# A change to a kernel

A Trainium2 kernel in raw Bass. Each change is traced through the code before it is run; then its result is given, and at the end why.

## The inputs

From the reference program:

~~~python
D_MODEL = 1024
BATCH = 1
SEQ = 1024
DEPTH = 1
DEC_BATCH = 8
DEC_SEQ = 4
PAST_LEN = 1024
PAGE_SIZE = 128
HEAD_DIM = 64
NSA_HEADS = 8
NSA_GROUPS = 2
NSA_HPG = NSA_HEADS // NSA_GROUPS
RET_HEADS = 4
RET_DK = 64
RET_DV = 64
MEM_HEADS = 4
N_MEM = 256
CMP_BLK = 32
CMP_STRIDE = 16
CMP_HID = 256
SLC_BLK = 64
N_SEL = 16
WINDOW = 512
Q_BLK = 128
RET_CHUNK = 128
N_EXPERTS = 32
TOP_K = 4
D_FF = 1024
SWIGLU_LIMIT = 7.0
SWIGLU_ALPHA = 1.702
MOE_BLK = 128
EPS = 1e-6
NEG = -1e30
BIG = 1e9
ROPE_BASE = 10000.0
SLC_RATIO = SLC_BLK // CMP_STRIDE
CMP_OVL = CMP_BLK // CMP_STRIDE - 1
NSA_Q_COLS = NSA_HEADS * HEAD_DIM
NSA_KV_COLS = 2 * NSA_GROUPS * HEAD_DIM
NSA_GATE_COLS = 3 * NSA_HEADS
RET_QK_COLS = RET_HEADS * RET_DK
RET_V_COLS = RET_HEADS * RET_DV
MEM_Q_COLS = MEM_HEADS * HEAD_DIM
SPLIT_SIZES = (NSA_Q_COLS, NSA_KV_COLS, NSA_KV_COLS, NSA_KV_COLS, NSA_GATE_COLS,
               RET_QK_COLS, RET_QK_COLS, RET_V_COLS, RET_V_COLS, MEM_Q_COLS)
~~~

The reference program's inputs, by name, type and shape:

~~~text
x_prompt: float32 [1, 1024, 1024]
x_sample: float32 [8, 4, 1024]
mem_prompt: float32 [1, 256, 1024]
cache_cmp_kv: float32 [1, 80, 128, 2, 2, 64]
cache_slc_kv: float32 [1, 80, 128, 2, 2, 64]
cache_win_kv: float32 [1, 8, 512, 2, 2, 64]
state_ret: float32 [1, 8, 4, 64, 64]
cache_mem_kv: float32 [1, 8, 256, 2, 4, 64]
page_table: int32 [8, 8]
norm1_g: float32 [1, 1024]
w_in: float32 [1, 1024, 2584]
q_norm_g: float32 [1, 64]
k_norm_cmp_g: float32 [1, 64]
k_norm_slc_g: float32 [1, 64]
k_norm_win_g: float32 [1, 64]
cmp_pe_k: float32 [1, 32, 64]
cmp_w1_k: float32 [1, 2048, 256]
cmp_w2_k: float32 [1, 256, 64]
cmp_pe_v: float32 [1, 32, 64]
cmp_w1_v: float32 [1, 2048, 256]
cmp_w2_v: float32 [1, 256, 64]
ret_norm_g: float32 [1, 64]
mem_norm_g: float32 [1, 1024]
w_mem_kv: float32 [1, 1024, 512]
mem_q_norm_g: float32 [1, 64]
mem_k_norm_g: float32 [1, 64]
w_out: float32 [1, 1024, 1024]
norm2_g: float32 [1, 1024]
w_router: float32 [1, 1024, 32]
b_router: float32 [1, 32]
w_up: float32 [1, 32, 1024, 2048]
b_up: float32 [1, 32, 2048]
w_down: float32 [1, 32, 1024, 1024]
b_down: float32 [1, 32, 1024]
~~~

## The kernel

This version passes the check below. Parts that the changes do not touch are left out, as marked.

~~~python
import concourse.bass as bass
from concourse import mybir
from contextlib import ExitStack
ALU = mybir.AluOpType
ACT = mybir.ActivationFunctionType
AX = mybir.AxisListType
F32 = mybir.dt.float32
BF16 = mybir.dt.bfloat16
I32 = mybir.dt.int32
P = 128
D = 1024
KC = D // P
S = 1024
PT = S // P
DB, QS = 8, 4
SR = DB * QS
T = S + SR
# ... lines 18 to 26 left out
NCMP = 63
HID = 256
# ... lines 29 to 46 left out
def shape_tables():
# ... lines 48 to 54 left out
    cend = np.arange(NCMP) * 16 + 31
# ... lines 56 to 62 left out
    pos[:SR, PT] = S + np.arange(SR) % QS
# ... lines 64 to 137 left out
SRC = [(8, 1), (0, 4), (4, 4)]
# ... lines 139 to 158 left out
def phase_project(nc, k):
# ... lines 160 to 162 left out
    SL = [(0, 512), (512, 512), (1024, 512), (1536, 512), (2048, 368), (2416, 168)]
# ... lines 164 to 166 left out
    with ExitStack() as ctx:
        sb = lambda n, s, d=F32: ctx.enter_context(nc.sbuf_tensor(n, s, d))
        ps = lambda n, s, d=F32: ctx.enter_context(nc.psum_tensor(n, s, d))
        sem = k.sem
# ... lines 171 to 193 left out
        s_w = [sem(f"w_in_loaded{n}") for n in range(len(SL) + 1)]
# ... lines 195 to 204 left out
        s_out = [sem(f"z_stored{j}") for j in range(2)]
# ... lines 206 to 217 left out
        def _(sp):
# ... lines 219 to 222 left out
            wv = i["w_in"][0].rearrange("(c p) n -> p c n", p=P)
            def load_w(n):
                c0, cn = SL[n]
                sp.dma_start(w[:, :, c0:c0 + cn], wv[:, :, c0:c0 + cn]).then_inc(s_w[n], 16)
            load_x(0)
            for j in range(4):
                sp.dma_start(w[:, 2 * j:2 * j + 2, 0:512], wv[:, 2 * j:2 * j + 2, 0:512]).then_inc(s_w0[j], 16)
# ... lines 230 to 244 left out
            for t in range(NA):
# ... lines 246 to 251 left out
                if t == NT - 1:
                    sp.wait_ge(s_zmm, zs(NT - 1) + 1)
                    sp.dma_start(wm, i["w_mem_kv"][0].rearrange("(c p) n -> p c n", p=P)).then_inc(s_w[len(SL)], 16)
# ... lines 255 to 289 left out
            k.z_stored = [(s_out[t % 2], stored(t)) for t in (NA - 2, NA - 1)]
# ... lines 291 to 312 left out
        def _(pe):
# ... lines 314 to 322 left out
            def project(t):
                R = rows(t)
                pe.wait_ge(s_xnT, 2 * t + (2 if t else 1))
                for n, (c0, cn) in enumerate(slices(t)):
                    s = zs(t) + n
                    if t == 0 and n:
                        pe.wait_ge(s_w[n], 16)
                    if t == NT and n == 0:
                        pe.wait_ge(s_w[len(SL)], 16)
# ... lines 332 to 609 left out
                        state = Rbd[pair][own, own]
                        ins = nc.vector.scalar_tensor_tensor(out=state, in0=state, scalar=C[own, at["decay"]][:, pair:pair + 1],
                                                             in1=oR[own, 256 + 64 * pair:320 + 64 * pair], op0=ALU.mult, op1=ALU.add)
                ins.then_inc(s_R, 1)
            nc.vector.memset(hss[:], 1.0).then_inc(s_one, 1)
            nc.vector.memset(Rbd[0], 0.0)
            nc.vector.memset(Rbd[1], 0.0).then_inc(s_R, 1)
            dve.wait_ge(s_gt, 1)
            link(nc.vector.tensor_copy(gx[:, 0, :], oR[:, 0:KC]))
            pre(0)
            normed_columns(0)
            for t in range(NA):
                if t == 1:
                    dve.wait_ge(s_c, 16 * 11)
                    nc.vector.tensor_scalar(gq[:], gq[:], HD ** -0.5, None, ALU.mult).then_inc(s_g0, 1)
                if t + 1 < NA and ahead(t + 1):
                    pre(t + 1)
                if t >= 1:
                    norm(t - 1)
                if t + 1 < NA:
                    if not ahead(t + 1):
                        pre(t + 1)
                    normed_columns(t + 1)
                if 1 <= t <= PT:
                    retention(t - 1)
            norm(NA - 1)
def phase_compress(nc, k):
    i, o, at, C, B = k.i, k.o, k.at, k.C, k.B
    SEQ = [("T", 0, 0), ("T", 0, 1), ("M", 0, 0), ("M", 0, 1), ("T", 1, 0), ("S", 0, 0), ("T", 1, 1), ("N", 0, 0),
           ("S", 0, 1), ("M", 1, 0), ("T", 2, 0), ("S", 1, 0), ("M", 1, 1), ("T", 2, 1), ("N", 1, 0), ("S", 1, 1),
           ("M", 2, 0), ("S", 2, 0), ("M", 2, 1), ("N", 2, 0), ("S", 2, 1)]
    with ExitStack() as ctx:
        sb = lambda n, s, d=F32: ctx.enter_context(nc.sbuf_tensor(n, s, d))
        ps = lambda n, s, d=F32: ctx.enter_context(nc.psum_tensor(n, s, d))
        sem = k.sem
        xT = [sb(f"x2T{j}", [P, 4, G, 512]) for j in range(2)]
        rest_w = sb("weight_rest", [P, 4, HID])
        w1 = [[k.key_w[0][:, jj] for jj in range(8)] + [k.key_w[1][:, jj] for jj in range(5)] + [k.buT[:, 0:HID], k.buT[:, HID:2 * HID], k.bdT[:]],
              [k.value_w[jj % 2][:, jj // 2] for jj in range(12)] + [rest_w[:, jj] for jj in range(4)]]
        w2 = sb("w2", [P, 2, 2, HD])
        pe_c, gkc = k.pe_c, k.gkc
        bias = sb("cbias", [P, 4])
        hid = k.hid[:, 0:2 * 2 * 504].rearrange("p (a b n) -> p a b n", a=2, b=2)
        x2_of = [[k.hid.rearrange("p (t a x) -> p t a x", t=4, a=4)], k.x2, k.x2]
        of_v = xT[1][:].rearrange("p b g n -> p (b g n)")
        of_k = xT[0][:].rearrange("p b g n -> p (b g n)")
        qx = of_k[:, 1024 + NT * 256:1536 + NT * 256].rearrange("p (i b n) -> p i b n", i=2, b=DB)
        sTm = of_k[:SR, 1536 + NT * 256:1536 + NT * 256 + 4 * SR].rearrange("p (h n) -> p h n", h=4)
        vz = of_v[:SR, 1024:3072].rearrange("p (h b d) -> p h b d", h=4, b=DB)
        st = of_v[:, 3072:4096].rearrange("p (i b d) -> p i b d", i=2, b=DB)
        silu = xT[0][:].rearrange("p b g n -> p (b g n)")[:, 1024:1024 + NT * 256].rearrange("p (t x) -> p t x", t=NT)
        sq_r, ms, gain = sb("ret_sq", [P, 256]), sb("ret_ms", [P, NT * 4]), sb("ret_gain", [P, HD])
        share = sb("one_32nd", [P, 1])
        dram_state = lambda ap: ap[0].rearrange("b (i a) d e -> (a d) i b e", a=2)
        raw, sq, rt = sb("kc_raw", [P, 252]), sb("kc_sq", [P, 252]), sb("kc_rt", [P, 252])
        tp = [ps(f"ctp{j}", [P, 4, P]) for j in range(3)]
        acc = [ps(f"cacc{j}", [P, 512]) for j in range(2)]
        ret_o = [t[:SR, 0, :].rearrange("p (i n) -> p i n", i=2) for t in tp[1:]]
        kcp, vcp, bp = ps("kcp", [P, 512]), ps("vcp", [P, 512]), ps("cbp", [P, 512])
        s_w = [k.s_key_w, sem("value_weights_loaded")]
        s_s, s_x, s_xo = sem("cmp_small_loaded"), k.s_pairs, k.s_pool_pairs
        s_xa = [None] + [sem(f"act_pairs_loaded{j}") for j in range(2)]
        s_t, s_te = sem("pairs_transposed"), [sem("pairs_evicted_dve"), sem("pairs_evicted_act")]
        s_b, s_be = sem("pe_bias_done"), sem("pe_bias_evicted")
        s_m, s_g = sem("hidden_done"), sem("gelu_done")
        s_k, s_v = sem("kc_done"), sem("vc_done")
        s_raw, s_sq, s_mean, s_ms, s_rt, s_kc, s_vc = (sem("kc_raw_copied"), sem("kc_squared"), sem("kc_mean_done"),
            sem("kc_mean_square"), sem("kc_root"), sem("kc_ready"), sem("vc_ready"))
        s_dc = sem("cmp_dve_chain")
        s_l, s_z, s_q, s_rs, s_rm, s_ro, s_rd = (sem("state_loaded"), sem("qxi_zeroed"), sem("qxi_spread"), sem("s_ret_scores"),
                                                 sem("s_ret_masked"), sem("s_ret_out"), sem("s_ret_delta"))
        s_sg, s_rms, s_rrt, s_st, s_out, s_gt = (sem("silu_sigmoid"), sem("ret_mean_square"), sem("ret_root"), sem("state_updated"),
# ... lines 682 to 687 stand in the diff
            if op == "T":
                first_t[gi, kv] = nt_
                nt_ += SRC[gi][1] * G
            if op == "M":
                first_m[gi, kv] = nm_
                nm_ += 2
        by_phase = lambda ap: ap.rearrange("p (r n) -> p n r", r=8)
        in_order = lambda t: t[:].rearrange("p a b -> p (a b)").rearrange("p (n r) -> p n r", r=8)
        nT = lambda gi: SRC[gi][1] * G
        done_by = lambda n, e: (n + 1 - e) // 2
        block = ctx.enter_context(nc.Block())
        @block.sync
        def _(sp):
            first_b = at["dmaskTs"].stop
# ... lines 702 to 707 stand in the diff
            load_pages(k, sp, 1, (1, 2, 3), SP_PAGES, s_x)
            sp.dma_start(B[:, first_b:], i["tables_b"][:, first_b:]).then_inc(k.s_tables_b, 16)
            for j, n in enumerate(("k", "v")):
                sp.dma_start(w2[:, j], i[f"cmp_w2_{n}"][0].rearrange("(c p) d -> p c d", p=P)).then_inc(s_s, 16)
            sp.wait_ge(s_st, 1)
            for m in range(2):
                sp.dma_start(dram_state(o["ret_s"])[:, m], st[:, m]).then_inc(s_out, 16)
            sp.wait_ge(s_t, first_t[1, 1] + nT(1))
            load_pages(k, sp, 2, range(4), SP_PAGES, s_x)
            sp.wait_ge(s_out, 32)
        @block.gpsimd
        def _(pool):
            nc.gpsimd.memset(qx[:], 0.0).then_inc(s_z, 1)
            load_pages(k, pool, 1, (1, 2, 3), POOL_PAGES, s_xo)
            pool.wait_ge(s_t, first_t[1, 1] + nT(1))
            load_pages(k, pool, 2, range(4), POOL_PAGES, s_xo)
        @block.scalar
        def _(act):
            wv = i["cmp_w1_v"][0].rearrange("(c p) h -> p c h", p=P)
            for e in range(2):
                act.dma_start(k.value_w[e], wv[:, e:12:2]).then_inc(s_w[1], 16)
            for op, gi, kv in SEQ:
                nb = SRC[gi][1]
                if op == "T":
                    for m in range(nT(gi)):
                        n = first_t[gi, kv] + m
                        if n % 2 == 1:
                            act.wait_ge(s_t, n + 1)
                            if gi == 1 and kv == 0:
                                act.wait_ge(s_gt, 1)
                            if gi == 1 and kv == 1:
                                act.wait_ge(s_out, 32)
                            if gi >= 1:
# ... lines 741 to 749 stand in the diff
                if op == "M":
                    if gi == 0:
                        act.wait_ge(s_be, kv + 1)
                    if gi >= 1:
                        act.wait_ge((s_k, s_v)[kv], gi)
                    for hh in range(2):
                        n = first_m[gi, kv] + hh
# ... lines 757 to 766 stand in the diff
                        act.wait_ge(s_rms, 2)
                        nc.scalar.activation(ms[:, 0:4 * PT], ms[:, 0:4 * PT], ACT.Sqrt)
                        nc.scalar.activation(ms[:SR, 4 * PT:], ms[:SR, 4 * PT:], ACT.Sqrt).then_inc(s_rrt, 1)
                if (op, gi, kv) == ("N", 0, 0):
                    act.wait_ge(s_t, first_t[1, 1] + nT(1))
                    load_pages(k, act, 2, range(4), ACT_PAGES, s_xa)
        @block.tensor
        def _(pe):
            ident = C[:, at["ident"]]
            def retention():
                pe.wait_ge(s_l, 32)
                pe.wait_ge(s_q, 1)
                pe.wait_ge(s_rm, 1)
                for e in range(2):
                    pe.wait_ge(s_te[e], done_by(3, e))
                for h in range(4):
                    b = 64 * (h % 2)
                    out = ret_o[h % 2][:, h // 2, :]
                    nc.tensor.matmul(out, sTm[:, h, :], k.rvs[:, h * 64:h * 64 + 64], start=True, stop=False)
                    for r in range(DB):
                        mm = nc.tensor.matmul(out, qx[b:b + 64, h // 2, r, :], st[b:b + 64, h // 2, r, :], start=False, stop=(r == DB - 1))
                mm.then_inc(s_ro, 1)
                for h in range(4):
                    b = 64 * (h % 2)
                    mm = nc.tensor.matmul(ret_d[h // 2][b:b + 64, :], k.kz[:SR, h * 64:h * 64 + 64], vz[:, h].rearrange("p b e -> p (b e)"),
                                          start=True, stop=True)
                mm.then_inc(s_rd, 1)
            for h in range(4):
                b = 64 * (h % 2)
                mm = nc.tensor.matmul(ret_s[h % 2][:, h // 2, :], k.rT[b:b + 64, 4 + h // 2, :SR], k.rT[b:b + 64, h // 2, :SR],
                                      start=True, stop=True)
            mm.then_inc(s_rs, 1)
            for op, gi, kv in SEQ:
                b0, nb = SRC[gi]
                if op == "T":
                    if (gi, kv) == (1, 0):
                        pe.wait_ge(s_rc, 1)
                    if kv == 0:
                        pe.wait_ge(s_x[gi], 16 * (gi * nb * len(SP_PAGES) if gi else 4))
                        pe.wait_ge(s_xo[gi], 16 * (gi * nb * len(POOL_PAGES) if gi else 4))
                        if gi:
                            pe.wait_ge(s_xa[gi], 16 * gi * nb * len(ACT_PAGES))
                    for m in range(nT(gi)):
                        n = first_t[gi, kv] + m
                        if n >= 3:
                            for e in range(2):
                                pe.wait_ge(s_te[e], done_by(n - 2, e))
                        for jt in range(4):
                            if gi != 1:
                                mm = nc.tensor.transpose(tp[n % 3][:, jt, :], x2_of[gi][m // G][:, jt, kv * G + m % G, :], ident)
                                continue
                            for r in range(2):
                                c0 = 256 * r + 64 * (kv * G + m % G)
                                mm = nc.tensor.matmul(tp[n % 3][64 * r:64 * r + 64, jt, :], k.x2_rows[m // G][:, jt, c0:c0 + 64], ident,
                                                      start=True, stop=True)
# ... lines 822 to 833 stand in the diff
                    n_t = first_t[gi, kv] + nT(gi)
                    for e in range(2):
                        pe.wait_ge(s_te[e], done_by(n_t, e))
                    for hh in range(2):
                        n = first_m[gi, kv] + hh
                        if n >= 2:
                            pe.wait_ge(s_g, n - 1)
                        for jj in range(16):
                            rhs = xT[kv][:, :nb].rearrange("p b g m -> p (b g) m")[:, :, 64 * (jj % 8) + jj // 8:64 * (jj % 8) + jj // 8 + NCMP]
                            mm = nc.tensor.matmul(acc[n % 2][:, :nb * 126].rearrange("p (b n) -> p b n", n=NCMP),
                                                  w1[kv][jj][:, hh * P:hh * P + P], rhs, start=(jj == 0), stop=(jj == 15))
                        mm.then_inc(s_m, 1)
                        if gi == 0 and hh == 0:
                            pe.wait_ge(s_bp, kv + 1)
                            for part in range(2):
                                mm = nc.tensor.matmul(bp[:, HID * kv + part:HID * kv + part + 1], sq_r[:, part * P:part * P + P], share[:],
                                                      start=True, stop=True)
                            mm.then_inc(s_b, 1)
                    if gi == 0 and kv == 1:
                        retention()
                if op == "S":
                    pe.wait_ge(s_g, first_m[gi, kv] + 2)
                    if gi == 0 and kv == 0:
                        pe.wait_ge(s_s, 16 * 2)
                    h4 = lambda hh: hid[:, kv, hh, :nb * 126].rearrange("p (b g n) -> p g b n", g=G, n=NCMP)
                    if kv == 0:
                        pe.wait_ge(s_st, 1)
                        if gi >= 1:
                            pe.wait_ge(s_kc, gi)
                        for g in range(G):
                            for hh in range(2):
                                mm = nc.tensor.matmul(kcp[64 * g:64 * g + 64, :nb * NCMP].rearrange("p (b n) -> p b n", n=NCMP),
                                                      w2[:, 0, hh, :], h4(hh)[:, g], start=(hh == 0), stop=(hh == 1))
                        mm.then_inc(s_k, 1)
                    else:
                        if gi >= 1:
                            pe.wait_ge(s_vc, gi)
                        for b in range(nb):
                            for g in range(G):
                                for hh in range(2):
                                    mm = nc.tensor.matmul(vcp[:NCMP, (b * G + g) * HD:(b * G + g + 1) * HD],
                                                          h4(hh)[:, g, b, :], w2[:, 1, hh, :], start=(hh == 0), stop=(hh == 1))
                        mm.then_inc(s_v, 1)
                if op == "N":
                    pe.wait_ge(s_sq, gi + 1)
                    if gi == 0:
                        pe.wait_ge(k.s_tables_b, 16)
                    nc.tensor.matmul(kcp[:, 256:256 + nb * NCMP], B[:, at["blockmean"]], sq[:, :nb * NCMP],
                                     start=True, stop=True).then_inc(s_mean, 1)
        @block.vector
        def _(dve):
            n_dc = [0]
            def link(ins):
                n_dc[0] += 1
                ins.then_inc(s_dc, 1)
                dve.wait_ge(s_dc, n_dc[0])
            parts = ((P, slice(0, PT), 0, 4 * PT), (SR, slice(PT, NT), 4 * PT, 4 * NT))
            def sample_operands():
                dve.wait_ge(s_z, 1)
                for r in range(DB):
                    nc.vector.tensor_copy(qx[:, :, r, r * QS:(r + 1) * QS], k.rT[:, 2:4, r * QS:(r + 1) * QS])
                for done, value in k.z_stored:
                    dve.wait_ge(done, value)
                dve.wait_ge(s_tb, 16)
                for h in range(4):
                    last = nc.vector.tensor_tensor(vz[:, h], k.rvs[:, h * 64:h * 64 + 64].unsqueeze(1).broadcast_to([SR, DB, HD]),
                                                   bc(B[:SR, at["ofrow"]], HD), ALU.mult)
                last.then_inc(s_q, 1)
                dve.wait_ge(s_rs, 1)
                dm = B[:SR, at["dmaskTs"]].rearrange("p (i a n) -> p a i n", a=2, i=2)
                so = sTm[:].rearrange("p (i a) n -> p a i n", a=2)
                nc.vector.tensor_tensor(so[:, 0], ret_s[0][:], dm[:, 0], ALU.mult)
# ... lines 906 to 949 left out
            for op, gi, kv in SEQ:
                b0, nb = SRC[gi]
                nn = nb * NCMP
                if (op, gi, kv) == ("S", 0, 1):
# ... lines 954 to 968 left out
                if op == "S" and kv == 0:
                    dve.wait_ge(s_k, gi + 1)
                    nc.vector.tensor_copy(raw[:, :nn], kcp[:, :nn]).then_inc(s_raw, 1)
                if op == "S" and kv == 1:
                    dve.wait_ge(s_v, gi + 1)
                    nc.vector.tensor_copy(k.vc[:, b0:b0 + nb, :], vcp[:NCMP, :nb * P].rearrange("p (b x) -> p b x", b=nb)).then_inc(s_vc, 1)
                if op == "N":
                    dve.wait_ge(s_mean, gi + 1)
                    nc.vector.tensor_scalar(rt[:, :nn], kcp[:, 256:256 + nn], EPS, None, ALU.add).then_inc(s_ms, 1)
                    dve.wait_ge(s_rt, gi + 1)
                    link(nc.vector.reciprocal(rt[:, :nn], rt[:, :nn]))
                    nc.vector.scalar_tensor_tensor(out=k.kcT[:, b0:b0 + nb, :].rearrange("p b n -> p (b n)"), in0=raw[:, :nn], scalar=gkc[:, 0:1],
                                                   in1=rt[:, :nn], op0=ALU.mult, op1=ALU.mult).then_inc(s_kc, 1)
def phase_prompt(nc, k):
# ... lines 983 to 1018 left out
    with ExitStack() as ctx:
        sb = lambda n, s, d=F32: ctx.enter_context(nc.sbuf_tensor(n, s, d))
        ps = lambda n, s, d=F32: ctx.enter_context(nc.psum_tensor(n, s, d))
        sem = k.sem
        identb, causb, winb = sb("ident_b", [P, P], BF16), sb("causal_b", [P, P], BF16), sb("winlow_b", [P, P], BF16)
        cmpb = sb("cmpmask_b", [P, PT, NCMP], BF16)
        kcz = sb("kc_by_group", [P, 2 * NCMP])
# ... lines 1026 to 1029 left out
        Pc = spare[2][:, 0:8 * NCMP].rearrange("p (h n) -> p h n", h=8)
# ... lines 1031 to 1071 left out
        def _(pe):
            ident = C[:, at["ident"]]
            def scores(x):
# ... lines 1075 to 1081 left out
                if kind == "C":
                    for cc in range(HPG):
                        nc.tensor.matmul(t[:, cc * 2 * NCMP:(cc + 1) * 2 * NCMP], k.qT[:, cc, q], kcz[:], start=cc == 0, stop=False)
                    mm = mask(t[:, 0:8 * NCMP], cmpb[:, qt, :].unsqueeze(1).broadcast_to([P, 8, NCMP]))
# ... lines 1086 to 1117 left out
            def turn(y):
# ... lines 1119 to 1124 left out
                if kind == "C":
                    for cc in range(HPG):
                        mm = nc.tensor.transpose(out[:NCMP, cc * P:cc * P + P], Pc[:, 2 * cc + part[0], :], ident)
# ... lines 1128 to 1137 left out
            def values(y):
# ... lines 1139 to 1143 left out
                if kind == "C":
# ... lines 1145 to 1149 left out
                    mm = nc.tensor.matmul(ob[64 * g:64 * g + 64, :], k.vc[:, DB, 64 * g:64 * g + 64], src[:NCMP, :], start=True, stop=False)
# ... lines 1151 to 1185 left out
        def _(act):
# ... lines 1187 to 1216 left out
            def evict(y):
                x, part = STEPS[y]
                kind = UNITS[x][0]
                w = NCMP if kind == "C" else P
# ... lines 1221 to 1239 left out
        def _(dve):
# ... lines 1241 to 1245 left out
            def maxima(x):
# ... lines 1247 to 1252 left out
                if kind == "C":
                    s3 = t[:, 0:8 * NCMP].rearrange("p (h n) -> p h n", h=8)
# ... lines 1255 to 1257 left out
                    ins = nc.vector.tensor_tensor(Pc[:], s3, bc(cst[:, 0, :], NCMP), ALU.add)
# ... lines 1259 to 1267 left out
            def scale(x):
# ... lines 1269 to 1271 left out
                if kind == "C":
# ... lines 1273 to 1279 left out
                    ins = nc.vector.tensor_tensor(Pc[:], Pc[:], bc(cst[:, 2, :], NCMP), ALU.mult)
# ... lines 1281 to 1300 left out
            def spread_queries():
                dve.wait_ge(s_qz, 1)
                for st in range(2):
                    for g in range(G):
                        h = slice(64 * g, 64 * g + 64)
                        src = k.qT[h, :, S + 16 * st:S + 16 * st + 16].rearrange("p c (b q) -> p b c q", q=QS)
                        dst = k.Qf[h, st, :].rearrange("p (b y c q) -> p b y c q", b=DB // 2, y=2, q=QS)[:, :, g]
                        nc.vector.tensor_copy(dst, src)
                for a in range(2):
                    h = slice(64 * a, 64 * a + 64)
                    for m in range(2):
                        for y in range(2):
                            dst = k.Qm_all[h].rearrange("p (x y m r) -> p x y m r", x=4, y=2, m=2)[:, :, y, m, 16 * y + (2 * m + a) * QS:16 * y + (2 * m + a + 1) * QS]
                            src = k.mqT[h, m, S:T].rearrange("p (x y q) -> p x y q", y=2, q=QS)[:, :, y]
# ... lines 1315 to 1320 left out
            for g in range(G):
                nc.vector.tensor_copy(kcz[64 * g:64 * g + 64, g * NCMP:(g + 1) * NCMP], k.kcT[64 * g:64 * g + 64, DB, :])
# ... lines 1323 to 1357 left out
def load_w_out(eng, k, half, mix_loaded):
    wv = k.i["w_out"][0]
    c0 = slice(half * 512, half * 512 + 512)
    for g in range(G):
        heads = wv[4 * HD * g:4 * HD * (g + 1), c0].rearrange("(c r) n -> r c n", r=HD)
        eng.dma_start(k.w_out[half][64 * g:64 * g + 64, 0:4, :], heads).then_inc(k.s_w_out[half], 16)
    eng.dma_start(k.w_out[half][:, 4:8, :], wv[512:1024, c0].rearrange("(c p) n -> p c n", p=P)).then_inc(mix_loaded, 16)
def phase_sample(nc, k):
    i, o, at, C, B = k.i, k.o, k.at, k.C, k.B
    NB = DB // 2
    SL, NS, WN, NW, CM = 0, 1024, 1056, 1568, 1600
# ... lines 1369 to 1371 left out
    with ExitStack() as ctx:
        sb = lambda n, s, d=F32: ctx.enter_context(nc.sbuf_tensor(n, s, d))
        ps = lambda n, s, d=F32: ctx.enter_context(nc.psum_tensor(n, s, d))
        sem = k.sem
# ... lines 1376 to 1380 left out
        Pr, Pm = sb("Pr", [P, CM + NCMP]), sb("Pm", [P, 256])
# ... lines 1382 to 1390 left out
        s_mem, s_w_mix = k.s_mem, sem("w_out_mix_rows_loaded")
# ... lines 1392 to 1416 left out
            load_half(sp, 0, SP_HALF[0], lambda b: k.s_keys[b])
            sp.wait_ge(s_t, 12)
            load_window_half(sp, 0, s_keys_w)
            load_half(sp, 0, SP_HALF[1], lambda b: k.s_keys[b])
            sp.wait_ge(s_pv, 1)
            for m in range(2):
                load_half(sp, P, SP_HALF[m], lambda b: k.s_vals)
            sp.wait_ge(s_pv, 2)
            load_w_out(sp, k, 1, k.s_w_out[1])
            for t in range(2):
                sp.dma_start(k.x_early[t], i["x_prompt"][0, t * P:(t + 1) * P, :]).then_inc(k.s_x[t], 16)
        @block.gpsimd
        def _(pool):
            for m in range(2):
                pool.wait_ge(s_t, 4 * m + 4)
                load_half(pool, 0, POOL_HALF[m], lambda b: k.s_keys_pool[b])
            pool.wait_ge(s_pv, 1)
            for m in range(2):
                load_half(pool, P, POOL_HALF[m], lambda b: k.s_vals_pool)
        @block.tensor
        def _(pe):
            ident = C[:, at["ident"]]
            four = range(4)
            def turn(ch):
                st, j = CHUNKS[ch]
                if ch == 0:
                    pe.wait_ge(k.s_cache, 16 * NB * (len(sp_pages) + 1))
                    pe.wait_ge(k.s_cache_pool, 16 * NB * len(POOL_PAGES))
                if ch == 3:
                    pe.wait_ge(s_mem, 16 * DB)
                for u in four:
                    n = 4 * ch + u
                    if ch == 5 and u == 0:
                        pe.wait_ge(s_keys_w, 16 * NB)
                    if ch == 6:
                        pe.wait_ge(k.s_keys[u], 64)
                        pe.wait_ge(k.s_keys_pool[u], 64)
                    if n >= 3:
                        for e in range(2):
                            pe.wait_ge(s_te[e], evicted(n - 2, e))
                    for m in four:
                        if st == 2:
                            src = nat_m[2 * u + j][:, m % 2, (m // 2) * P:(m // 2 + 1) * P]
                        else:
                            src = nat[:, u, 4 * j + m, 0:P] if j < 2 else natw[:, u, m, 0:P]
                        mm = nc.tensor.transpose(tp[n % 3][:, m, :], src, ident)
                    mm.then_inc(s_t, 1)
            def score(ch):
                st, j = CHUNKS[ch]
                for e in range(2):
                    pe.wait_ge(s_te[e], evicted(4 * ch + 4, e))
                if st == 2:
                    for m in range(2):
                        for u in four:
                            mm = nc.tensor.matmul(ob[32 * u:32 * u + 32, 0:256], Qm(2 * u + j, m), kT[:, ch % 2, u, m * 256:m * 256 + 256],
                                                  start=j == 0 and m == 0, stop=j == 1 and m == 1)
                else:
                    out = sW[:] if j == 2 else sS[:, j * 512:j * 512 + 512]
                    for u in four:
                        mm = nc.tensor.matmul(out[32 * u:32 * u + 32, :], Qf[:, st, 32 * u:32 * u + 32], kT[:, ch % 2, u, :],
                                              start=True, stop=True)
                mm.then_inc(s_kb, 1)
            def new_rows(st):
                for b in four:
                    nc.tensor.matmul(sN[32 * b:32 * b + 32, 64:64 + NCMP], Qf[:, st, 32 * b:32 * b + 32], k.kcT[:, NB * st + b, :],
                                     start=True, stop=True)
                nc.tensor.matmul(sN[:, 0:SR], Qf[:, st, :], k.ksT[:, S:T], start=True, stop=True)
                nc.tensor.matmul(sN[:, SR:2 * SR], Qf[:, st, :], k.kwT[:, S:T], start=True, stop=True)
                nc.tensor.matmul(sN[:, 128:152], B[:SR, at["rowsel"]][:, st * P:st * P + P], k.gate[:SR, PT, :],
                                 start=True, stop=True).then_inc(s_n, 1)
            def sum_heads(st):
# ... lines 1488 to 1495 stand in the diff
                mm.then_inc(s_pt, 1)
# ... lines 1497 to 1503 stand in the diff
                        pe.wait_ge(s_pe[0], 4 * st + 1)
                    for m in four:
                        mm = nc.tensor.transpose(tp[1 + j][:, m, :], Pr[:, (4 * j + m) * P:(4 * j + m + 1) * P], ident)
                    mm.then_inc(s_pt, 1)
                pe.wait_ge(s_pe[0], 4 * st + 2)
                nc.tensor.transpose(tp[0][:SR, 0, :], Pr[:, NS:NS + SR], ident).then_inc(s_pt, 1)
            def values(st):
                if st == 0:
                    pe.wait_ge(s_ex, 4)
                else:
                    pe.wait_ge(s_og, 2)
                steps = [(PTs[:, 2, m * P:(m + 1) * P], lambda b, m=m: natw[:, b, m, P:2 * P]) for m in four]
                steps += [(PTs[:SR, 3, P:2 * P], lambda b: k.vw[:SR, PT, :]), (PTs[:NCMP, 3, 2 * P:3 * P], lambda b: k.vc[:, NB * st + b, :])]
                steps += [(PTs[:, pg // 4, (pg % 4) * P:(pg % 4 + 1) * P], lambda b, pg=pg: nat[:, b, pg, P:2 * P]) for pg in range(PAGES)]
                steps += [(PTs[:SR, 3, 0:P], lambda b: k.vs[:SR, PT, :])]
                for n, (pT, v) in enumerate(steps):
                    if n == 0:
                        pe.wait_ge(s_pe[0], 4 * st + 2)
                        if st == 1:
                            pe.wait_ge(s_vals_w, 16 * NB)
                    if n == 6:
                        pe.wait_ge(s_pe[1], st + 1)
                        if st == 1:
                            pe.wait_ge(k.s_vals, 64 * NB)
                            pe.wait_ge(k.s_vals_pool, 64 * NB)
                    if n in (10, 14):
                        pe.wait_ge(s_pe[0], 4 * st + (3 if n == 10 else 4))
                    for b in four:
                        mm = nc.tensor.matmul(ob[32 * b:32 * b + 32, 0:P], pT[:, 32 * b:32 * b + 32], v(b),
                                              start=n == 0, stop=n == len(steps) - 1)
                mm.then_inc(s_pv, 1)
            def first_half(chunks):
# ... lines 1536 to 1544 stand in the diff
            def turn_out(st):
                pe.wait_ge(s_og, 1 if st == 0 else 3)
                nc.tensor.transpose(sW[:, 0:P], og, ident).then_inc(s_ot, 1)
            new_rows(0)
            turn(0)
            sum_heads(0)
            turn(1)
            score(0)
            turn(2)
            score(1)
            turn(3)
            score(2)
            turn(4)
            score(3)
            score(4)
            for e in range(2):
                pe.wait_ge(s_te[e], evicted(20, e))
            turn_p(0)
            values(0)
            pe.wait_ge(s_sb, 1)
            new_rows(1)
            pe.wait_ge(s_pm, 1)
            for m in range(2):
                mm = nc.tensor.transpose(tp[1][:, m, :], Pm[:, m * P:m * P + P], ident)
            mm.then_inc(s_pt, 1)
            turn_out(0)
            pe.wait_ge(s_pm, 2)
            for y in range(2):
                for m in range(2):
                    for x in four:
                        mm = nc.tensor.matmul(ob[32 * x:32 * x + 32, 256 * y:256 * y + 256], PTs[:, 0, m * P + 32 * x:m * P + 32 * x + 32],
                                              nat_m[2 * x + y][:, m, 256:512], start=m == 0, stop=m == 1)
            mm.then_inc(s_pv, 1)
            turn(5)
            pe.wait_ge(s_og, 2)
            pe.wait_ge(s_mix, 1)
            for n in range(4):
                mm = nc.tensor.transpose(sW[:, n * P:n * P + P], om[:, n * P:n * P + P], ident)
            mm.then_inc(s_ot, 1)
            sum_heads(1)
            turn(6)
            pe.wait_ge(s_mix, 2)
            score(5)
            turn(7)
            score(6)
            score(7)
            for e in range(2):
                pe.wait_ge(s_te[e], evicted(32, e))
            turn_p(1)
            values(1)
            first_half(range(6, KC))
            turn_out(1)
        def evict_keys(eng, copy, ch, e):
            for u in range(4):
                n = 4 * ch + u
                if turned_by[n] != e:
                    continue
                eng.wait_ge(s_t, n + 1)
                if ch >= 2:
                    eng.wait_ge(s_kb, ch - 1)
                copy(kT[:, ch % 2, u, :], tp[n % 3][:].rearrange("p a b -> p (a b)")).then_inc(s_te[e], 1)
        @block.scalar
        def _(act):
            def exponential(out, src, bias, total, n):
                act.wait_ge(s_nm, n)
                nc.scalar.activation(out, src, ACT.Exp, bias=bias, accum_out=total).then_inc(s_ex, 1)
            def window_softmax(st, n):
                exponential(Pr[:, WN:CM], Pr[:, WN:CM], nm[:, st, 2:3], den[:, st, 2:3], n)
            def selected_softmax(st, n):
                exponential(Pr[:, SL:WN], Pr[:, SL:WN], nm[:, st, 1:2], den[:, st, 1:2], n)
            def turned_p(st):
                act.wait_ge(s_pt, 6 * st + 3)
                nc.scalar.copy(PTs[:, 0, :], tp[1][:].rearrange("p a b -> p (a b)")).then_inc(s_pe[1], 1)
            load_memory(act, k, (6, 7))
            exponential(Pr[:, CM:], sN[:, 64:64 + NCMP], nm[:, 0, 0:1], den[:, 0, 0:1], 1)
# ... lines 1620 to 1628 left out
            exponential(Pr[:, CM:], sN[:, 64:64 + NCMP], nm[:, 1, 0:1], den[:, 1, 0:1], 5)
            act.wait_ge(s_pv, 2)
            load_w_out(act, k, 0, s_w_mix)
# ... lines 1632 to 1637 left out
        def _(dve):
# ... lines 1639 to 1644 left out
            def cmp_softmax(st):
# ... lines 1646 to 1648 left out
                mx(nm[:, st, 0:1], sN[:, 64:64 + NCMP]).then_inc(s_nm, 1)
# ... lines 1650 to 1653 left out
            def select_blocks(st):
                dve.wait_ge(s_h, st + 1)
                link(nc.vector.tensor_copy(imp[:, 1:1 + NCMP], sN[:, 192:192 + NCMP]))
# ... lines 1657 to 1697 left out
            def turned_window(st):
# ... lines 1699 to 1702 left out
                nc.vector.tensor_copy(PTs[:NCMP, 3, 2 * P:3 * P], tp[0][:NCMP, 1, :]).then_inc(s_pe[0], 1)
# ... lines 1704 to 1708 left out
            def mix(st):
                dve.wait_ge(s_ot, 1 if st == 0 else 3)
                for g in range(G):
                    h = slice(64 * g, 64 * g + 64)
                    src = sW[h, 0:P].rearrange("p (b y c q) -> p b y c q", b=NB, y=2, q=QS)[:, :, g]
                    dst = k.mixT[h, 0:4, S + 16 * st:S + 16 * st + 16].rearrange("p c (b q) -> p b c q", q=QS)
# ... lines 1715 to 1744 left out
            for a in range(2):
                h = slice(64 * a, 64 * a + 64)
                for m in range(2):
                    for y in range(2):
                        c0 = (2 * y + m) * P
                        src = sW[h, c0:c0 + P].rearrange("p (x y h q) -> p x y h q", x=4, y=2, q=QS)[:, :, y, 2 * m + a]
                        last = nc.vector.tensor_copy(k.mixT[h, 6 + m, S:T].rearrange("p (x y q) -> p x y q", y=2, q=QS)[:, :, y], src)
# ... lines 1752 to 1762 left out
def phase_moe(nc, k):
    i, at, C, B = k.i, k.at, k.C, k.B
    with ExitStack() as ctx:
        sb = lambda n, s, d=F32: ctx.enter_context(nc.sbuf_tensor(n, s, d))
        ps = lambda n, s, d=F32: ctx.enter_context(nc.psum_tensor(n, s, d))
        sem = k.sem
# ... lines 1769 to 1811 left out
        ones_e, nb, inc, st, over, cap = (row(n) for n in range(6))
# ... lines 1813 to 1821 left out
        s_w, s_g, s_x = k.s_w_out, sem("e_small_loaded"), k.s_x
# ... lines 1823 to 1879 left out
        def need(eng, semaphore, value, absorb=False):
            if isinstance(value, int) and value <= 0:
                return
            eng.wait_ge(semaphore, value)
            if absorb and not isinstance(value, int):
# ... lines 1885 to 1909 left out
        def _(sp):
# ... lines 1911 to 1933 left out
            wv = i["w_router"][0].rearrange("(y c b j) n -> y c j b n", y=2, c=4, b=4)
            for y in range(2):
                for c in range(4):
                    sp.dma_start(wr[32 * c:32 * c + 32, y::2, :], wv[y, c]).then_inc(s_g, 16)
# ... lines 1938 to 1948 left out
            for b in range(4):
                sp.dma_start(k.h_dram[S:T, 256 * b:256 * b + 256], h[0][32 * b:32 * b + 32, 0:256]).then_inc(s_hs, 16)
# ... lines 1951 to 1953 left out
            for b in range(4):
                sp.dma_start(k.acc_dram[S:T, 256 * b:256 * b + 256], x2[0][32 * b:32 * b + 32, 0:256]).then_inc(s_st[0], 16)
# ... lines 1956 to 2000 left out
        def _(pool):
# ... lines 2002 to 2040 left out
            for h in range(2):
                pool.wait_ge(s_yT, 8 * LAST + 4 * (h + 1))
                half_row = last_sum[:, 512 * h:512 * h + 512]
                nc.gpsimd.indirect_dma_start(out=xp_halves, out_offset=at_rows(last_idx[:, 1 + h:2 + h]), in_=half_row, in_offset=None,
                                             bounds_check=2 * S - 1, oob_is_err=False).then_inc(s_le, 16)
# ... lines 2046 to 2058 left out
        def _(pe):
            ident = C[:, at["ident"]]
            def out(t, n, between=None):
                if t >= 2:
                    pe.wait_ge(s_x2, 2 * t - 3 + n)
                if t == 0:
                    pe.wait_ge(s_w[1], 16 * 3)
# ... lines 2066 to 2071 left out
            def out_sample(n, chunks):
                if chunks[0] == 0:
                    pe.wait_ge(s_x2, 2 * PT - 3 + n)
                for c in chunks:
                    for b in range(4):
                        mm = nc.tensor.matmul(op[0][n][32 * b:32 * b + 32, 0:P], k.mixT[:, c, S:T],
                                              w[n][:, c, :].rearrange("p (c b j) -> p b c j", b=4, j=32)[:, b],
                                              start=(c == 0), stop=(c == KC - 1))
                if chunks[-1] == KC - 1:
# ... lines 2081 to 2132 left out
                nc.tensor.matmul(rk[:R, 0:NE], B[:, at["before"]][:, :R], M[:, t, :], start=False, stop=True).then_inc(s_rk, 1)
# ... lines 2134 to 2195 left out
            def expert(n, N):
                need(pe, s_hT, groups(n + 1))
                for c in range(8):
# ... lines 2199 to 2201 left out
                    for h in range(2):
                        w0 = (c % 4) * P
                        for kk in range(KC):
                            mm = nc.tensor.matmul(up[c % 2][:, h, :N], U[c // 4][:, h, kk, w0:w0 + P], hT[:, kk, :N],
# ... lines 2206 to 2222 left out
                for d in range(8):
# ... lines 2224 to 2227 left out
                    for kk in range(KC):
                        if d == 0:
                            need(pe, s_a, n * 8 + kk + 1)
                        mm = nc.tensor.matmul(dn[d % 2][:, :N], Dn[:, kk // 4, kk % 4, d * P:d * P + P], aT[:, kk, :N],
# ... lines 2232 to 2238 left out
        def _(act):
# ... lines 2240 to 2305 left out
            def body(n, N, e, behind=None):
# ... lines 2307 to 2313 left out
                for c in range(8):
                    need(act, s_gl, n * 8 + c + 1)
                    nc.scalar.activation(sg[:, c % 2, :N], gl[:, c % 2, :N], ACT.Sigmoid, scale=ALPHA).then_inc(s_sg, 1)
# ... lines 2317 to 2323 left out
                for d in range(8):
                    need(act, s_dn, n * 8 + d + 1)
                    nc.scalar.activation(yT[:, d, :N], dn[d % 2][:, :N], ACT.Identity, bias=bd[:, d:d + 1]).then_inc(s_yT, 1)
# ... lines 2327 to 2342 left out
        def _(dve):
# ... lines 2344 to 2496 left out
            def body(n, N, bu, behind=None):
# ... lines 2498 to 2501 left out
                for c in range(8):
                    b = c % 2
                    need(dve, s_up, n * 8 + c + 1)
                    V.tensor_scalar(gl[:, b, :N], up[b][:, 0, :N], bu[:, c:c + 1], LIMIT, ALU.add, ALU.min).then_inc(s_gl, 1)
                    V.tensor_scalar(ln[:, b, :N], up[b][:, 1, :N], bu[:, 8 + c:9 + c], 1.0 - LIMIT, ALU.add, ALU.max).then_inc(s_ln, 1)
                    need(dve, s_sg, n * 8 + c + 1)
                    V.tensor_tensor(gm[:, b, :N], gl[:, b, :N], sg[:, b, :N], ALU.mult).then_inc(s_gm, 1)
                    need(dve, s_gm, n * 8 + c + 1)
                    V.scalar_tensor_tensor(out=aT[:, c, :N], in0=ln[:, b, :N], scalar=1.0 + LIMIT, in1=gm[:, b, :N],
# ... lines 2511 to 2513 left out
                    if behind is not None and c == 1 and not last_one:
                        give_y(behind, groups_of[behind])
                        if N < RUN_WIDTHS[behind]:
                            dve.wait_ge(s_yr, added(behind + 1))
                            link(V.memset(yT[:, :, N:RUN_WIDTHS[behind]], 0.0))
            def overflow_list():
                V.memset(nb, 0.0)
# ... lines 2521 to 2529 left out
                for j in range(OB_MAX):
                    link(V.scalar_tensor_tensor(out=nb, in0=over, scalar=float(j * OB), in1=nb, op0=ALU.is_gt, op1=ALU.add))
                link(V.tensor_tensor_scan(inc, ones_e, nb, 0.0, ALU.mult, ALU.add))
                V.tensor_copy(obe[:, NOB:NOB + 1], inc[:, NE - 1:NE])
                link(V.tensor_tensor(st, inc, nb, ALU.subtract))
# ... lines 2535 to 2555 left out
            def last_rows():
# ... lines 2557 to 2561 left out
                link(V.tensor_scalar(f[:, 3:4], tok, float(S), float(4 * S), ALU.is_lt, ALU.mult))
                link(V.scalar_tensor_tensor(out=f[:, 3:4], in0=tok, scalar=float(-S), in1=f[:, 3:4], op0=ALU.add, op1=ALU.add))
# ... lines 2564 to 2615 left out
def program(nc, i, o, at):
    k = Ctx()
    k.i, k.o = i, o
    with ExitStack() as ctx:
        taken = []
        def sem(name):
            taken.append(nc.alloc_semaphore(name))
            return taken[-1]
# ... lines 2624 to 2627 left out
        k.sem = sem
# ... lines 2629 to 2639 left out
        with ExitStack() as att:
# ... lines 2641 to 2648 left out
            rg_oret = sb("rg_oret", [P, 2 * NT * 256])
# ... lines 2650 to 2660 left out
            nB, nk, nv = i["tables_b"].shape[1], (DB + 1) * NCMP, (DB + 1) * P
            def kept(home):
                k.kept = home[:, 0:nB + nk + nv]
                k.B = home[:, 0:nB]
                k.kcT = home[:, nB:nB + nk].rearrange("p (b n) -> p b n", n=NCMP)
                k.vc = home[:NCMP, nB + nk:nB + nk + nv].rearrange("p (b x) -> p b x", x=P)
            with ExitStack() as early:
                k.w_in = early.enter_context(nc.sbuf_tensor("w_in", [P, KC, IN], F32))
# ... lines 2669 to 2681 left out
            with ExitStack() as dec:
# ... lines 2683 to 2690 left out
                homes += [t[:, 0:S] for t in (k.ksT, k.kwT)] + [flat(t)[:, 0:1024] for t in (k.vs, k.vw)]
# ... lines 2692 to 2702 left out
_INS = ['x_prompt', 'x_sample', 'mem_prompt', 'cache_cmp_kv', 'cache_slc_kv', 'cache_win_kv', 'state_ret',
        'cache_mem_kv', 'page_table', 'norm1_g', 'w_in', 'q_norm_g', 'k_norm_cmp_g', 'k_norm_slc_g', 'k_norm_win_g',
        'cmp_pe_k', 'cmp_w1_k', 'cmp_w2_k', 'cmp_pe_v', 'cmp_w1_v', 'cmp_w2_v', 'ret_norm_g', 'mem_norm_g',
        'w_mem_kv', 'mem_q_norm_g', 'mem_k_norm_g', 'w_out', 'norm2_g', 'w_router', 'b_router', 'w_up', 'b_up',
        'w_down', 'b_down']
_OUTS = [("xp", (1, S, D)), ("xs", (DB, QS, D)), ("cmp_p", (1, 1, S, 2, G, HD)), ("slc_p", (1, 1, S, 2, G, HD)),
# ... lines 2709 to 2731 left out
~~~

## The check

Each version is built for the chip and then run in the instruction-level simulator with its race detector on. The run must end, and the outputs must be finite and agree with the reference within bounds. A version can fail by a data race, a semaphore race, a deadlock, NaN or inf, wrong values, a read of memory that it has not written, or a refusal by the build. The simulator fills memory that was never written with NaN and refuses most reads of bytes that still belong to an earlier tile.

## Change 1, to the kernel above

~~~diff
--- before.py
+++ after.py
@@ -682,6 +682,7 @@
                                            sem("state_stored"), sem("gates_ready_ret"))
         ret_d = [kcp, vcp]
         ret_s = [t[:SR, 0:2 * SR].rearrange("p (i n) -> p i n", i=2) for t in ret_d]
+        s_rest = sem("rest_of_value_weights_loaded")
         s_bp, s_rc, s_tb, s_gn = sem("pe_bias_parts_copied"), sem("s_ret_out_copied"), sem("sample_tables_loaded"), sem("ret_gain_loaded")
         first_t, first_m, nt_, nm_ = {}, {}, 0, 0
         for op, gi, kv in SEQ:
@@ -702,6 +703,7 @@
             sp.dma_start(B[:, 0:first_b], i["tables_b"][:, 0:first_b]).then_inc(s_tb, 16)
             for done, value in k.z_stored:
                 sp.wait_ge(done, value)
+            sp.dma_start(rest_w[:], i["cmp_w1_v"][0].rearrange("(c p) h -> p c h", p=P)[:, 12:16]).then_inc(s_rest, 16)
             sp.dma_start(gain[:], i["ret_norm_g"].broadcast_to([P, HD])).then_inc(s_gn, 16)
             for m in range(2):
                 sp.dma_start(st[:, m], dram_state(i["state_ret"])[:, m]).then_inc(s_l, 16)
@@ -741,9 +743,6 @@
                                 act.wait_ge(s_m, first_m[gi - 1, kv] + 2)
                             nc.scalar.copy(by_phase(xT[kv][:, m // G, m % G, :]), in_order(tp[n % 3])).then_inc(s_te[1], 1)
                 if (op, gi, kv) == ("T", 0, 1):
-                    for done, value in k.z_stored:
-                        act.wait_ge(done, value)
-                    act.dma_start(rest_w[:], wv[:, 12:16]).then_inc(s_w[1], 16)
                     for R, ts in ((P, slice(0, PT)), (SR, slice(PT, NT))):
                         nc.scalar.activation(silu[:R, ts], k.rg[:R, ts], ACT.Sigmoid).then_inc(s_sg, 1)
                     load_pages(k, act, 1, range(4), ACT_PAGES, s_xa)
@@ -757,10 +756,12 @@
                         act.wait_ge(s_m, n + 1)
                         nc.scalar.activation(hid[:, kv, hh, :nb * 126], acc[n % 2][:, :nb * 126], ACT.Gelu_apprx_tanh,
                                              bias=bias[:, 2 * kv + hh:2 * kv + hh + 1]).then_inc(s_g, 1)
-                if op == "N":
+                if op == "S" and kv == 0:
                     nn = nb * NCMP
                     act.wait_ge(s_raw, gi + 1)
                     nc.scalar.activation(sq[:, :nn], raw[:, :nn], ACT.Square).then_inc(s_sq, 1)
+                if op == "N":
+                    nn = nb * NCMP
                     act.wait_ge(s_ms, gi + 1)
                     nc.scalar.activation(rt[:, :nn], rt[:, :nn], ACT.Sqrt).then_inc(s_rt, 1)
                     if gi == 1:
@@ -822,12 +823,14 @@
                         mm.then_inc(s_t, 1)
                 if op == "M":
                     if gi == 0:
-                        pe.wait_ge(s_w[kv], 16 * (4 - kv))
+                        pe.wait_ge(s_w[kv], 64 if kv == 0 else 32)
                         pe.wait_ge(k.s_enc, 64)
                         if kv:
                             pe.wait_ge(s_be, 1)
                         for jj in range(16):
                             q = 32 * (jj % 4)
+                            if kv and jj == 12:
+                                pe.wait_ge(s_rest, 16)
                             mm = nc.tensor.matmul(bp[q:q + 32, HID * kv:HID * kv + HID], pe_c[:, kv, jj:jj + 1].broadcast_to([P, 32]),
                                                   w1[kv][jj], start=jj < 4, stop=jj >= 12)
                         mm.then_inc(s_b, 1)
@@ -1488,8 +1491,6 @@
                 pe.wait_ge(s_hp, st + 1)
                 nc.tensor.matmul(sN[:, 192:192 + NCMP], B[:, at["headsum"]], Pr[:, CM:], start=True, stop=True).then_inc(s_h, 1)
             def turn_p(st):
-                if st == 1:
-                    first_half(range(0, 4))
                 pe.wait_ge(s_p, 3 * st + 1)
                 for m in four:
                     mm = nc.tensor.transpose(tp[2][:, m, :], Pr[:, WN + m * P:WN + m * P + P], ident)
@@ -1497,7 +1498,7 @@
                 nc.tensor.transpose(tp[0][:SR, 0, :], Pr[:, NW:NW + SR], ident)
                 nc.tensor.transpose(tp[0][:NCMP, 1, :], Pr[:, CM:], ident).then_inc(s_pt, 1)
                 if st == 1:
-                    first_half(range(4, 6))
+                    first_half(range(0, 6))
                 for j in range(2):
                     pe.wait_ge(s_p, 3 * st + 2 + j)
                     if j == 1:
@@ -1536,9 +1537,9 @@
                 if chunks[0] == 0:
                     pe.wait_ge(k.s_w_out[0], 32)
                     pe.wait_ge(s_sb, 2)
-                if chunks[0] == 4:
-                    pe.wait_ge(s_w_mix, 16)
                 for c in chunks:
+                    if c == 4:
+                        pe.wait_ge(s_w_mix, 16)
                     mm = nc.tensor.matmul(k.first_out[:, 0:512], k.mixT[:, c, 0:P], k.w_out[0][:, c, :], start=c == 0, stop=c == KC - 1)
                 if chunks[-1] == KC - 1:
                     mm.then_inc(k.s_projected, 1)
~~~

### Trace

1. Hunks in order.
 - Hunk 1 creates semaphore `s_rest`.
 - Hunk 2 adds an SP load of `rest_w` (chunks 12:16 of `cmp_w1_v`, 128 rows each), +16 on `s_rest`, after SP's `z_stored` waits.
 - Hunk 3 removes ACT's `z_stored` waits and its `rest_w` load on `s_w[1]` at T(0,1).
 - Hunk 4 moves the `Square` (`raw` to `sq`, `s_sq`) from N to S with kv 0.
 - Hunk 5 changes PE's weight waits to 64 and 32, and adds `s_rest` at `jj == 12`.
 - Hunks 6 and 7 merge `first_half(0..4)` and `(4..6)` into one call after the window transposes.
 - Hunk 8 moves the `s_w_mix` wait inside the chunk loop.

2. Counts of hunks 1, 2 and 5. ACT's loop `for e in range(2)` puts 2 × 16 = 32 on `s_w[1]`, and the removed load was the third 16. The old target was 16 × (4 - 1) = 48; the new 32 matches what remains. For kv 0, 16 × 4 = 64 is unchanged. `s_rest` has one producer and the target 16, which is the full count the Trainium skill's DMA page asks for.

3. Is `rest_w` read before it lands? `w1[1]` places `rest_w` at jj 12..15. The bias loop for kv 1 reads jj 0..11 from `value_w`, then meets `pe.wait_ge(s_rest, 16)` at jj 12. The hidden matmuls with `w1[1][12..15]` come later on PE. Every read of it follows the wait. The four partial groups at q = 0, 32, 64, 96 start on jj 0..3 and stop on 12..15; a wait between them changes no flag.

4. Does the moved load overwrite bytes that a z store still reads? The new line stands directly after SP's loop `sp.wait_ge(done, value)` over the same `k.z_stored` list that ACT used. SP needs nothing from PE before it in the printed lines, and its next long wait, `s_st`, comes after. No cycle through `s_rest` appears. The view and shape are unchanged: [P, 4, HID] on both sides, a plain load that SP may issue.

5. The waits removed from ACT also stood before the sigmoid into `silu`. That writes `xT[0]` floats 1024..3327 (NT = 9, 9 × 256 = 2304). Can this hit a z buffer still being stored? In the same tile, floats 0..1023 receive ACT's copy n = 1 in T(0,0), before ACT's old waits, and `qx` at 3328..3839 receives the Pool memset at the head of its block with no z wait. So both sides of `silu` were written without that guard. Guarded new writes sit, among others, in `xT[1]` (`vz`, `st`), in `rest_w` and in `gain`. A z row as wide as `SL`, 2416 + 168 = 2584 floats, would not fit inside 2304 floats without touching a neighbour.

6. That width argument is not final: the z tiles' declaration is left out. There is a possible second order: ACT's n = 3 copy needs `s_t` at 4, and PE's n = 3 transpose needs `s_te[0]` at 1 from DVE, whose `sample_operands` waits on `z_stored`. Where it is called is left out too. No printed line shows an overlap, so this stays a residual risk.

7. Other ACT writes after the removed waits. The page loads go to `k.x2_rows`, which Pool also loads at once with no z wait. ACT's `sq` write waits `s_raw`, which follows `s_k`, which follows PE's `s_st` at S(0,0); `s_st` signals the DVE update of `st`, itself loaded after SP's z waits. That write is ordered.

8. The moved `Square`: can ACT's wait at S deadlock? At S(0,0) ACT has finished T(1,0), so its odd copies up to n = 11 are out. PE's S(0,0) needs `s_g` 2 (ACT M(0,0), done), `s_s` 32 and `s_st` 1. ACT's next printed action in the old order was T(1,1), where n = 13 needs `s_t` 14, issued by PE after its S(0,0). Thus `s_st` could not depend on a later ACT step before either. DVE reaches S(0,0) after T(1,0) and raises `s_raw` to 1.

9. S(1,0): PE needs `s_g` at 4 + 2 = 6, from M(1,0), and `s_kc` 1, from DVE's N(0,0); ACT has passed both its M(1,0) and N(0,0). PE's T(2,0) needs ACT's page loads, issued at N(0,0). S(2,0) needs M(2,0) and `s_kc` 2 from N(1,0), both earlier on ACT. `s_raw` reaches 2 and 3 without help from a later ACT step.

10. Can the early `sq` write overtake PE's read of the previous one? ACT's S(1,0) follows its own N(0,0), where it waited `s_ms` 1; that follows DVE's `s_mean` 1, attached to the PE matmul that read `sq`. For gi = 2, N(1,0) supplies `s_ms` 2. `raw` is rewritten by DVE at S(1,0) only after its N(0,0), which waited `s_rt` 1, raised by ACT after the first Square. Both buffers are safe. `nn` is assigned in each branch.

11. Hunks 6 to 8: the st 1 window transposes now come before the `k.s_w_out[0]` and `s_sb` 2 waits. Did those guard anything there? They read `Pr` and write `tp[2]` and `tp[0]`. `s_p` at 4 gates `Pr`, and the two waits on `evicted(32, e)` before `turn_p(1)` free `tp`. In st 0 the same transposes run without the `k.s_w_out[0]` and `s_sb` 2 waits.

12. Merged chunks: c = 0 starts the group after `s_w_out[0]` 32 and `s_sb` 2; c = 4 meets `s_w_mix` 16; 6 and 7 follow in `range(6, KC)`. Only chunk 7 signals. Transposes no longer stand between chunks 3 and 4, and accumulation order is unchanged. ACT issues the `w_out` loads after `s_pv` 2, which PE raised before `turn(5)`; no cycle.

13. Weighing: counts, values, liveness and reuse close. The riskiest access is the sigmoid into `silu` without the z waits; the unguarded `qx` memset and n = 1 copy beside it speak against overlap, though the layout is not printed. The riskiest new read, `rest_w` at jj 12, is closed by `pe.wait_ge(s_rest, 16)`. The forecast is a pass, with a data race as the alternative.

Verdict before the run: it passes the check (chance of passing: 83 in 100).

### Result

The version passed the check.

## Why change 1 passed

A near version failed with a data race:

~~~text
RaceCondition: Single-core race (core 0)
READ(rg_oret) without proper synchronization with prior op WRITE(rg_oret) that updates w_out_mix_rows_loaded to 16, but this READ only waited on w_out_mix_rows_loaded >= 0 since its last clear or decrement (11 increments before that are not counted). The prior op is SDMA packets on HWDGE queue of Activation (qActDynamicHW) engines 0,1,2,3,4,5,6,7,8,9,10,11,12,13,14,15 (#36 on engine 0).
[cut]
~~~

From that version to this one:

~~~diff
--- before.py
+++ after.py
@@ -1538,7 +1538,7 @@
                     pe.wait_ge(k.s_w_out[0], 32)
                     pe.wait_ge(s_sb, 2)
-                if chunks[0] == 4:
-                    pe.wait_ge(s_w_mix, 16)
                 for c in chunks:
+                    if c == 4:
+                        pe.wait_ge(s_w_mix, 16)
                     mm = nc.tensor.matmul(k.first_out[:, 0:512], k.mixT[:, c, 0:P], k.w_out[0][:, c, :], start=c == 0, stop=c == KC - 1)
                 if chunks[-1] == KC - 1:
~~~

The place that could most easily have broken is the merged call `first_half(range(0, 6))`. Before, two calls started at chunks 0 and 4, so a test on `chunks[0] == 4` met the second one. After the merge the printed calls start at 0 and 6; no call starts at 4, and that test would never fire.

The version asks `if c == 4:` inside `for c in chunks:`, so `pe.wait_ge(s_w_mix, 16)` stands just before the matmul that reads `k.w_out[0][:, 4, :]`. `load_w_out` writes `k.w_out[half][:, 4:8, :]` under `mix_loaded`, which `load_w_out(act, k, 0, s_w_mix)` binds to `s_w_mix`. Chunks 6 and 7 follow on the same PE queue, behind that wait.

The near version kept the old test. Its message names a read of `rg_oret` that only waited on `w_out_mix_rows_loaded` >= 0, against a write by the Activation DMA queue that updates it to 16. That is the skipped wait. The reader is likely the chunk 4 matmul; the message names no instruction. The rule comes from the message and from the Trainium skill's DMA page: only the full count of 16 shows that the data landed.

On a chip. No chip run of this version is shown, and a pass in the simulator leaves that open.

The trace in hindsight. The forecast was right. Step 12 decided it: "c = 4 meets `s_w_mix` 16; 6 and 7 follow". It did not spell out that the old test would be skipped after the merge, and step 13 ranked `silu` as the riskiest place instead.

Step 8's counts hold: T(0,0) and T(0,1) have two tiles each, so T(1,0) is n = 4 to 11 and T(1,1) is n = 12 to 19; ACT's first copy there is n = 13, needing `s_t` 14.

Step 5 is inexact in two places. ACT's copy n = 1 goes to `xT[0][:, 0, 1, :]`, floats 512..1023, not 0..1023. Its list of guarded writes leaves out `sTm`, at floats 3840..3967 of `xT[0]`, which DVE writes after its own `z_stored` waits. The unguarded writes on both sides of `silu` remain as the step says.

Steps 5 and 6 rested on the omitted z layout; the pass settles that doubt for the simulator only.

To carry over. When calls that pass ranges to a helper are merged, check every wait in the helper that tests the first element of the range: a boundary that is now inside a range no longer triggers it.
